# A change to a kernel

A Trainium2 kernel in raw Bass. Each change is traced through the code before it is run; then its result is given, and at the end why.

## The inputs

From the reference program:

~~~python
D_MODEL = 1024
BATCH = 1
SEQ = 512
DEPTH = 1
N_MEM = 256
D_MIX = D_MODEL
D_MLSTM = D_MIX // 2
N_MLSTM_HEADS = 4
MLSTM_HEAD_DIM = D_MLSTM // N_MLSTM_HEADS
MLSTM_CHUNK = 128
CONV_WIDTH = 5
D_GMLP = D_MIX - D_MLSTM
N_GMLP_GROUPS = 4
GMLP_GROUP_DIM = D_GMLP // N_GMLP_GROUPS
GMLP_CHUNK = 128
N_GATES = 4 * N_MLSTM_HEADS
PROJ_COLS = 4 * D_MLSTM + N_GATES + 2 * D_GMLP
N_XATTN_HEADS = 4
XATTN_HEAD_DIM = D_MODEL // N_XATTN_HEADS
N_EXPERT_GROUPS = 4
EXPERTS_PER_GROUP = 8
N_EXPERTS = N_EXPERT_GROUPS * EXPERTS_PER_GROUP
TOP_K_IN_GROUP = 2
D_EXPERT = D_MODEL // 2
MOE_BLOCK = 128
RMS_EPS = 1e-6
LN_EPS = 1e-5
NEG_INIT = -1e30
DEPTH_2 = 2
N_BRANCH = 4
BRANCH_WIDTH = 256
HEAD_DIM = 64
N_HEADS = BRANCH_WIDTH // HEAD_DIM
MLA_Q_RANK = 256
MLA_KV_RANK = 128
MLA_NOPE_DIM = 64
MLA_ROPE_DIM = 32
MLA_V_DIM = BRANCH_WIDTH // N_HEADS
ROPE_BASE = 10000.0
CONV_CH = BRANCH_WIDTH
CONV_WIDTH_2 = 31
FORGET_BIAS_INIT = 3.0
Q_BLOCK = 128
N_GROUPS = 4
TOP_K = 2
def setup_inputs(seed=0):
    out = dict(first_inputs(seed))
    for name, value in second_inputs(seed + 1).items():
        if name != "x":
            out[name + "_2"] = value
    return out
def setup_inputs(seed=0):
    import zlib
    import numpy as np
    out = dict(_drawn_inputs(seed))
    spreads = {}
    factors = {'conv_b': 4.621,
     'ln_v_b': 3.822,
     'b_rg': 3.634,
     'b_re': 4.284,
     'b_gate_2': 8.0,
     'b_forget_2': 64.0,
     'mla_q_norm_2': 8.0,
     'mla_kv_norm_2': 8.0,
     'conv_b_2': 5.443,
     'conv_ln_g_2': 8.0,
     'conv_ln_b_2': 7.07,
     'b_router_group_2': 6.294,
     'b_router_expert_2': 5.291}
    for name, (base, spread) in spreads.items():
        noise = np.random.default_rng([zlib.crc32(name.encode()), seed]).standard_normal(out[name].shape)
        drawn = base * np.exp(spread * noise) if base else spread * noise
        out[name] = jnp.asarray(drawn.astype(out[name].dtype))
    for name, factor in factors.items():
        out[name] = (out[name] * factor).astype(out[name].dtype)
    return out
~~~

## The kernel

This version passes the check below. Parts that the changes do not touch are left out, as marked.

~~~python
from contextlib import ExitStack
import numpy as np
import concourse.bass as bass
from concourse import mybir
from concourse.alu_op_type import AluOpType as ALU
P = 128
F32 = mybir.dt.float32
F32R = mybir.dt.float32r
HI, LO = 0, 1
I32 = mybir.dt.int32
U32 = mybir.dt.uint32
ACT = mybir.ActivationFunctionType
AX_X = mybir.AxisListType.X
BIG = 1e30
D = 1024
S = 512
DC = D // P
TT = S // P
# ... lines 19 to 25 left out
class Stage:
    def __init__(self, nc, name):
        self.nc, self.name, self.stack, self.sems = nc, name, ExitStack(), []
    def __enter__(self):
        return self
    def sb(self, name, shape, dtype=F32, side=None):
        return self.stack.enter_context(self.nc.sbuf_tensor(f"{self.name}_{name}", shape, dtype, side=side))
    def sem(self, name):
        handle = self.nc.alloc_semaphore(f"{self.name}_{name}")
        self.sems.append(handle)
        return handle
    def __exit__(self, kind, value, trace):
        if kind is None:
            self.nc.clear_and_free_semaphores(self.sems)
            self.nc.all_engine_barrier()
        self.stack.close()
        return False
class Chain:
    def __init__(self, engine, semaphore):
        self.engine, self.semaphore, self.count = engine, semaphore, 0
    def __call__(self, instruction):
        self.count += 1
        instruction.then_inc(self.semaphore, 1)
        self.engine.wait_ge(self.semaphore, self.count)
# ... lines 50 to 53 left out
        self.chunk, self.operands, self.rows, self.n, self.engine, self.out = chunk, operands, rows, n, engine, out
WIDTH = 256
FIRST = 4
def dense(nc, name, k, chunks, items, raw_ring=3, side=None, before=None, act_side=None, pe_side=None, banks=8,
          act_item=None, sp_side=None):
    ps = k["ps"]
# ... lines 60 to 71 left out
    with Stage(nc, name) as st:
        raw = st.sb("raw", [P, raw_ring, deepest, widest])
        w = st.sb("w", [P, 2, 2, deepest, widest], F32R)
        landed = [st.sem(f"weights_landed{i}") for i in range(raw_ring)]
# ... lines 76 to 81 left out
        emptied = {"act": st.sem("emptied_by_act"), "dve": st.sem("emptied_by_dve")}
# ... lines 83 to 95 left out
        with nc.Block() as block:
            @block.sync
            def _(sp):
                for c, dram in enumerate(chunks):
                    if c >= raw_ring:
                        wait_low(sp, c - raw_ring)
                    if c == 0:
                        for n in range(first):
                            span = slice(n * step, (n + 1) * step)
                            sp.dma_start(raw_of(0)[:, span], dram[:, span]).then_inc(first_landed[n], 16)
                    else:
                        sp.dma_start(raw_of(c), dram).then_inc(landed[c % raw_ring], 16)
                    if c == raw_ring - 1 and sp_side is not None:
                        sp_side(sp)
# ... lines 110 to 172 left out
            def _(dve):
# ... lines 174 to 188 left out
                for c in range(len(chunks)):
                    if c + 1 < len(chunks):
                        low(c + 1)
                    for i, it in enumerate(items):
                        if it.chunk == c and it.engine == "dve":
                            dve.wait_ge(bank_full, i + 1)
                            it.out(nc.vector, ps[0:it.rows, i % banks, 0:it.n]).then_inc(emptied["dve"], 1)
# ... lines 196 to 200 left out
def by_token(chunk, hT, t, a, b, engine, out, kc=DC):
    return Item(chunk, lambda w: [(hT[:, p, c, t * P:(t + 1) * P], w[:, q, c, a:b]) for c in range(kc) for p, q in PARTS],
                P, b - a, engine, out)
def by_feature(chunk, hT, a, engine, out, n=S, kc=DC):
    return Item(chunk, lambda w: [(w[:, p, c, a:a + P], hT[:, q, c, 0:n]) for c in range(kc) for p, q in PARTS],
                P, n, engine, out)
class TurnSplit:
    def __init__(self, nc, k, tiles, src, dst, n, factor=None, bias=None, spare=None):
        self.nc, self.k, self.tiles, self.src, self.dst, self.n, self.factor = nc, k, tiles, src, dst, n, factor
# ... lines 210 to 218 left out
        return self.k["ps"][:, self.reserved + c % (8 - self.reserved), 0:self.tiles * P]
    def turn(self, c):
        for t in range(self.tiles):
            last = self.nc.tensor.transpose(self.bank(c)[:, t * P:(t + 1) * P], self.src(t, c), self.k["ident"][:])
# ... lines 223 to 226 left out
    def high(self, act, c):
        act.wait_ge(self.full, c + 1)
        scale = 1.0 if self.factor is None else self.factor[:, c:c + 1]
        high = self.dst[:, HI, c, :]
        if self.bias is None:
            self.nc.scalar.activation(high, self.bank(c), ACT.Identity, scale=scale).then_inc(self.high_ready, 1)
# ... lines 233 to 238 left out
        self.nc.scalar.activation(high, self.bank(c), ACT.Identity, scale=scale, bias=bias).then_inc(self.high_ready, 1)
        act.wait_ge(self.high_ready, c + 1)
        self.nc.scalar.activation(self.spare[:, c, :], high, ACT.Identity, scale=-1.0, bias=bias).then_inc(self.away_ready, 1)
    def low(self, dve, c):
        vec = self.nc.vector
        low, high = self.dst[:, LO, c, :], self.dst[:, HI, c, :]
        if self.bias is not None and c % 2 == 1:
            dve.wait_ge(self.high_ready, c + 1)
            vec.tensor_tensor(low, self.spare[:, c, :], high, ALU.subtract).then_inc(self.low_ready, 1)
# ... lines 248 to 258 left out
        if self.factor is None:
            vec.tensor_tensor(low, self.bank(c), high, ALU.subtract).then_inc(self.low_ready, 1)
        else:
            vec.scalar_tensor_tensor(low, self.bank(c), self.factor[:, c:c + 1], high, ALU.mult,
                                     ALU.subtract).then_inc(self.low_ready, 1)
class Split:
    def __init__(self, nc, src, dst, factor):
        self.nc, self.src, self.dst, self.factor, self.n = nc, src, dst, factor, src.shape[1]
# ... lines 267 to 273 left out
    def high(self, act, c):
        self.nc.scalar.activation(self.dst[:, HI, c, :], self.src[:, c, :], ACT.Identity,
                                  scale=self.factor).then_inc(self.high_ready, 1)
    def low(self, dve, c):
        dve.wait_ge(self.high_ready, c + 1)
        self.nc.vector.scalar_tensor_tensor(self.dst[:, LO, c, :], self.src[:, c, :], self.factor,
                                            self.dst[:, HI, c, :], ALU.mult, ALU.subtract).then_inc(self.low_ready, 1)
def turn_split(nc, name, k, tiles, src, dst, n, factor=None, pe_side=None):
    turned = TurnSplit(nc, k, tiles, src, dst, n, factor)
    with Stage(nc, name) as st:
        turned.begin(st)
        with nc.Block() as block:
            @block.tensor
            def _(pe):
                turned.pe(pe)
                if pe_side is not None:
                    pe_side(pe)
            @block.scalar
            def _(act):
                for c in range(n):
                    turned.high(act, c)
            @block.vector
            def _(dve):
                for c in range(n):
                    turned.low(dve, c)
def plain(nc, out, gain=None):
    def f(eng, src):
        if eng is nc.scalar:
            return eng.activation(out, src, ACT.Identity, scale=1.0 if gain is None else gain)
        if gain is None:
# ... lines 304 to 347 stand in the diff
        self.column, self.mask, self.row, self.shift, self.add = column, mask, row, shift, add
def causal_units(mask, row=None):
    units = []
    for h in range(4):
        for i in range(TT):
            hi = (i + 1) * P
            units.append(Unit(h, i, 0, hi, h * TT + i, mask[:, S - P - i * P:S - P - i * P + hi], row and row(h)[:, 0:hi]))
    return units
def attention(nc, name, k, kind, units, query, key, value, out, dv, scale, branches=None, act_head=None, dve_head=None):
    ps, ident, vec, sca = k["ps"], k["ident"], nc.vector, nc.scalar
    U = len(units)
    late = 1 if kind in ("stick", "mlstm") else 0
    with Stage(nc, name) as st:
# ... lines 361 to 378 left out
        chain = st.sem("dve_chain")
        achain = st.sem("act_chain")
# ... lines 381 to 392 left out
        with nc.Block() as block:
            if branches is not None:
                @block.sync
                def _(sp):
                    branches.load_on(sp)
# ... lines 398 to 432 left out
            def _(act):
# ... lines 434 to 438 left out
                for n in range(steps):
# ... lines 440 to 442 left out
                    if n < U:
# ... lines 444 to 446 left out
                        if kind in ("softmax", "decayed"):
                            wait(act, t_full, n - 1)
                            src = buf(lg, n) if u.mask is not None else scores(n)
                            sca.activation(buf(pr, n), src, ACT.Exp, bias=nm[:, n:n + 1],
                                           scale=scale if kind == "softmax" else 1.0,
                                           accum_out=den[:, n:n + 1]).then_inc(w_ready, 1)
# ... lines 453 to 475 left out
            def _(dve):
# ... lines 477 to 479 left out
                for n in range(steps):
# ... lines 481 to 510 left out
                    if late and 0 <= m < U:
                        wait(dve, mid, m + 1)
                        if kind == "mlstm":
                            wait(dve, sc_full, m + 1)
                            wait(dve, t_full, m - 1)
                            vec.scalar_tensor_tensor(buf(pr, m), scores(m), scale, buf(tmp, m), ALU.mult, ALU.mult,
                                                     accum_out=den[:, m:m + 1]).then_inc(w_ready, 1)
# ... lines 518 to 530 left out
                    if 0 <= m < U:
# ... lines 532 to 538 left out
                        dst = out(u.head, u.tile)
# ... lines 540 to 579 left out
def start_up(nc, k, x, rows_of_x, h, columns, column_rows, loads, col):
    vec, sca = nc.vector, nc.scalar
    with Stage(nc, "up") as st:
        stats = st.sb("stats", [P, TT, D // 256, vec.BN_STATS_DIM])
        mv = st.sb("mv", [P, TT, vec.BN_AGGR_DIM])
        r = st.sb("r", [P, 5, TT])
        x_landed = [st.sem(f"x_landed{t}") for t in range(TT)]
        columns_landed, late_landed, made, chain, cleared, mean_ready, root_ready, factors_ready = (
# ... lines 588 to 591 left out
            def _(sp):
                for t in range(TT):
                    sp.dma_start(x[:, t, :], rows_of_x[t * P:(t + 1) * P]).then_inc(x_landed[t], 16)
                sp.dma_start(columns[:], column_rows).then_inc(columns_landed, 16)
                for dst, src in loads:
                    sp.dma_start(dst, src).then_inc(late_landed, 16)
                sp.wait_ge(late_landed, 16 * len(loads))
            @block.gpsimd
            def _(pool):
                make_constants(nc, k, pool, made)
# ... lines 602 to 627 left out
            def _(act):
                act.wait_ge(cleared, 1)
                sca.activation(r[:, 4, 0:1], r[:, 4, 1:2], ACT.Sqrt)
                for t in range(TT):
                    act.wait_ge(mean_ready, t + 1)
                    sca.activation(r[:, 1, t:t + 1], r[:, 0, t:t + 1], ACT.Sqrt).then_inc(root_ready, 1)
                    act.wait_ge(factors_ready, t + 1)
                    sca.activation(h[:, t, :], x[:, t, :], ACT.Identity, scale=r[:, 2, t:t + 1])
class ExpertRing:
    def __init__(self, nc, st, w_gate_up, w_down, ff, early):
        self.st, self.w_gate_up, self.w_down, self.ff = st, w_gate_up, w_down, ff
        self.n = 3 * 512 // ff
        self.gu, self.wd = {}, {}
        self.landed = [[st.sem(f"{m}_landed{s}") for m in ("gate_up", "down")] for s in range(self.n)]
# ... lines 642 to 676 left out
        self.both = st.sb("both", [P, TT, NE])
        self.loads = [(self.w[:, :, 0:NG], w_rg.rearrange("(c p) n -> p c n", p=P)),
                      (self.w[:, :, NG:], w_re.rearrange("(c p) n -> p c n", p=P)),
                      (self.bias[:, 0:NG], b_rg.partition_broadcast(P)), (self.bias[:, NG:], b_re.partition_broadcast(P))]
def moe(nc, name, k, x, rows_dram, scaled, gain, bias, ring, router, norm, alpha=1.0, finish=None):
# ... lines 682 to 687 left out
    ident, ps = k["ident"], k["ps"]
    y_dram = nc.dram_tensor(f"{name}_dram_y", [4 * S, D // 2], F32).ap()
    spare_dram = nc.dram_tensor(f"{name}_dram_spare", [5, SLOTS], F32).ap()
    with Stage(nc, name) as st:
# ... lines 692 to 700 left out
        hot, both, gpad, gmax, emax = router.hot, router.both, router.gpad, router.gmax, router.emax
# ... lines 702 to 724 left out
        chain = st.sem("dve_chain")
# ... lines 726 to 755 left out
        (centred, squared, mean_ready, root_ready, factors_ready, normed) = (
            st.sem(n) for n in ("centred", "squared", "mean_ready", "root_ready", "factors_ready", "normed"))
# ... lines 758 to 1132 left out
    def __init__(self, centre, eps, columns, rows, out=None):
        self.centre, self.eps, self.columns, self.rows, self.out = centre, eps, columns, rows, out
# ... lines 1135 to 1137 left out
        for name, width in sizes:
            self.at[name] = (n, n + width)
            n += width
        self.width = n
COLS = Columns([("g_mix", 8), ("g_xattn", 8), ("g_mem", 8), ("g_moe", 8), ("conv_w", 40), ("conv_b", 8), ("b_s", 4)]
# ... lines 1143 to 1149 left out
def mixer_one(nc, k, x, col, i):
    ps, vec, sca = k["ps"], nc.vector, nc.scalar
    H, DH = 4, P
    with Stage(nc, "mix") as sx:
# ... lines 1154 to 1158 left out
        with Stage(nc, "mixa") as sa:
# ... lines 1160 to 1167 left out
            chunks = [chunk_of(w, a, b) for a, b in spans]
            items = []
# ... lines 1170 to 1196 left out
            stats = sa.sb("stats", [P, TT, 2, vec.BN_STATS_DIM])
            mv = sa.sb("mv", [P, TT, vec.BN_AGGR_DIM])
# ... lines 1199 to 1207 left out
            BANKS = 5
# ... lines 1209 to 1215 left out
            def by_dve(dve, c, emptied):
# ... lines 1217 to 1284 left out
            def by_act(act, c):
                if c in (5, 6):
                    act.wait_ge(tapped, 20 * (c - 4))
                    for q in range(4 * (c - 5), 4 * (c - 4)):
                        last = sca.activation(qk[:, q, :], acc[:, q, :], ACT.Silu, bias=col("conv_b")[:, q:q + 1])
                    last.then_inc(silu_ready, 1)
                if c == 7:
                    link = Chain(act, act_chain)
                    act.wait_ge(f_ready, 1)
                    act.preload_act_table_set("natural_log_exp_and_others")
                    link(sca.activation(a_[:], f[:], ACT.Abs))
                    link(sca.activation(e_[:], a_[:], ACT.Exp, scale=-1.0))
                    sca.activation(l1[:], e_[:], ACT.Ln, bias=1.0).then_inc(ln_ready, 1)
                if c == 8:
                    act.wait_ge(mean_ready, 1)
                    sca.activation(root[:, 1], root[:, 0], ACT.Sqrt).then_inc(root_ready, 1)
            def by_pe(pe, n):
# ... lines 1302 to 1306 left out
                    nc.tensor.matmul(backward, k["after"][:], ls[:, :, 4:8], start=True, stop=False)
# ... lines 1308 to 1346 left out
            with Stage(nc, "mixg") as st:
                junk = st.sb("junk", [P, H, P])
                ss = st.sb("ss", [P, TT, 4, H])
                squared, mean_ready, root_ready, chain, act_chain = (
                    st.sem(n) for n in ("squared", "mean_ready", "root_ready", "dve_chain", "act_chain"))
                with nc.Block() as block:
                    @block.scalar
                    def _(act):
                        link = Chain(act, act_chain)
                        def root(t):
                            act.wait_ge(mean_ready, t + 1)
                            sca.activation(ss[:, t, 2], ss[:, t, 1], ACT.Sqrt).then_inc(root_ready, 1)
                        for t in range(TT):
                            for h in range(H):
                                last = sca.activation(junk[:, h], hs[:, t, h * P:(h + 1) * P], ACT.Square,
                                                      accum_out=ss[:, t, 0, h:h + 1])
                            link(last)
                            act.sem_inc(squared, 1)
                            if t:
                                root(t - 1)
                        root(TT - 1)
                    @block.vector
                    def _(dve):
                        link = Chain(dve, chain)
                        def mean(t):
                            dve.wait_ge(squared, t + 1)
                            vec.tensor_scalar(ss[:, t, 1], ss[:, t, 0], 1.0 / P, 1e-6, ALU.mult, ALU.add).then_inc(mean_ready, 1)
                        mean(0)
                        for t in range(TT):
                            if t + 1 < TT:
                                mean(t + 1)
                            dve.wait_ge(root_ready, t + 1)
                            link(vec.reciprocal(ss[:, t, 3], ss[:, t, 2]))
                            for h in range(H):
                                cs = slice(h * P, (h + 1) * P)
                                vec.scalar_tensor_tensor(y[:, t, cs], hs[:, t, cs], ss[:, t, 3, h:h + 1], o[:, t, cs],
                                                         ALU.mult, ALU.mult)
        project_onto(nc, "mixo", k, hT, i["w_out"][0], x, 1.0,
                     TurnSplit(nc, k, TT, lambda t, c: y[:, t, c * P:(c + 1) * P], hT, DC))
def project_onto(nc, name, k, hT, w, x, alpha, before):
    chunks = [chunk_of(w, a, a + WIDTH) for a in range(0, D, WIDTH)]
    items = []
    for c in range(D // WIDTH):
        for t in range(TT):
# ... lines 1391 to 1397 stand in the diff
    chunks = [chunk_of(w_dram, a, a + WIDTH) for a in range(0, D, WIDTH)]
    n_chunks, RAW = len(chunks), raw_ring
    step = DC // FIRST
    GROUP = 2 if first is None else TT
    before.reserve(GROUP)
    last_of = lambda c: (c + 1) * TT
    with Stage(nc, name) as st:
# ... lines 1405 to 1411 stand in the diff
        first_landed = [st.sem(f"first_landed{n}") for n in range(FIRST)]
        skip = 0 if first is None else 1
        raw_of = lambda c: raw[:, (c - skip) % RAW] if c >= skip else first[0]
        first_high_ready, first_low_ready = st.sem("first_high_ready"), st.sem("first_low_ready")
        (router_landed, high_ready, low_ready, bank_full, summed, chain, mean_ready, root_ready, factors_ready, normed,
         turned, out_by_act, out_by_dve, routed, logits_read, hot_ready, ranked) = (st.sem(n) for n in (
             "router_landed", "high_ready", "low_ready", "bank_full", "summed", "dve_chain", "mean_ready", "root_ready",
             "factors_ready", "normed", "turned", "out_by_act", "out_by_dve", "routed", "logits_read", "hot_ready", "ranked"))
# ... lines 1420 to 1430 left out
        both = router.both
        with nc.Block() as block:
            @block.sync
            def _(sp):
                def load(c):
                    if c == 0:
                        for n in range(FIRST):
                            span = slice(n * step, (n + 1) * step)
                            sp.dma_start(raw_of(0)[:, span], chunks[0][:, span]).then_inc(first_landed[n], 16)
                    else:
                        sp.dma_start(raw_of(c), chunks[c]).then_inc(landed[(c - skip) % RAW], 16)
                for c in range(skip, RAW + skip):
                    load(c)
                for dst, src in router.loads:
                    sp.dma_start(dst, src).then_inc(router_landed, 16)
# ... lines 1446 to 1459 left out
            def _(pe):
# ... lines 1461 to 1479 left out
                def route(t):
                    if t == 0:
                        pe.wait_ge(router_landed, 16 * len(router.loads))
# ... lines 1483 to 1492 left out
                    nc.tensor.matmul(rank[:, t, :], k["before"][:], both[:, t, :], start=t == 0, stop=False)
# ... lines 1494 to 1574 left out
            def _(dve):
# ... lines 1576 to 1581 left out
                def low(c):
                    dve.wait_ge(high_ready, c)
                    vec.tensor_tensor(w[:, c % 2, LO], raw_of(c), w[:, c % 2, HI], ALU.subtract).then_inc(low_ready, 1)
                def add(c, t):
# ... lines 1586 to 1593 left out
                    vec.scalar_tensor_tensor(xs, xs, alpha, ps[:, i % 8, 0:WIDTH], ALU.mult, ALU.add).then_inc(summed, 1)
                    dve.wait_ge(summed, i + 1)
                    link(vec.bn_stats(stats[:, t, c, :], xs))
                def factors(t):
                    at = slice(t, t + 1)
                    link(vec.bn_aggr(mv[:, t, :], stats[:, t]))
                    if bias is None:
                        link(vec.scalar_tensor_tensor(r[:, 4, at], mv[:, t, 0:1], mv[:, t, 0:1], mv[:, t, 1:2], ALU.mult, ALU.add))
                        vec.tensor_scalar(r[:, 0, at], r[:, 4, at], eps, None, ALU.add).then_inc(mean_ready, 1)
                    else:
                        vec.tensor_scalar(r[:, 0, at], mv[:, t, 1:2], eps, None, ALU.add).then_inc(mean_ready, 1)
                    dve.wait_ge(root_ready, t + 1)
                    if bias is None:
                        vec.reciprocal(r[:, 2, at], r[:, 1, at]).then_inc(factors_ready, 1)
                    else:
                        link(vec.reciprocal(r[:, 2, at], r[:, 1, at]))
                        vec.scalar_tensor_tensor(r[:, 3, at], mv[:, t, 0:1], -1.0, r[:, 2, at], ALU.mult, ALU.mult
                                                 ).then_inc(factors_ready, 1)
# ... lines 1612 to 1623 left out
                def choose(t):
# ... lines 1625 to 1630 left out
                    dve.sem_inc(logits_read, 1)
# ... lines 1632 to 1648 left out
                for c in range(n_chunks - 1):
# ... lines 1650 to 1652 left out
                for t in range(TT):
                    add(n_chunks - 1, t)
# ... lines 1655 to 1661 left out
def cross_attention(nc, k, x, col, i, router, ring, rows_dram):
    MT = i["mem"].shape[1] // P
    M = MT * P
    with Stage(nc, "xa") as sx:
        h = sx.sb("h", [P, TT, D])
        hT = sx.sb("hT", [P, 2, DC, S], F32R)
        with Stage(nc, "xb") as sb:
            qT = sb.sb("qT", [P, DC, S])
            kT = sb.sb("kT", [P, DC, M])
# ... lines 1671 to 1680 stand in the diff
            items = []
            eng = lambda n: "act" if n % 2 else "dve"
            for c in range(4):
                for j in range(2):
                    items.append(by_feature(c, hT, j * P, eng(j), plain(nc, qT[:, 2 * c + j, :])))
            for c in range(4):
                for j in range(2):
                    items.append(by_feature(4 + c, mT, j * P, eng(j), plain(nc, kT[:, 2 * c + j, :]), n=M))
            for c in range(4):
# ... lines 1690 to 1697 stand in the diff
                      lambda hd, t: [qT[:, 2 * hd + j, t * P:(t + 1) * P] for j in range(2)],
                      lambda hd, lo, hi: [kT[:, 2 * hd + j, lo:hi] for j in range(2)],
                      lambda hd, c: v[:, c, hd * 256:(hd + 1) * 256], lambda hd, t: h[:, t, hd * 256:(hd + 1) * 256],
                      256, 256 ** -0.5)
        project_route(nc, "xao", k, hT, i["w_o_x"][0], x, 1.0,
                      TurnSplit(nc, k, TT, lambda t, c: h[:, t, c * P:(c + 1) * P], hT, DC), router, ring, 1e-6,
                      lambda t: h[:, t % 2, :], h[:, 2:4, :].rearrange("p n (c s) -> p n c s", c=DC), col("g_moe"),
                      store=rows_dram, raw_ring=2)
class Rope:
    def __init__(self, nc, st, k):
# ... lines 1708 to 1710 left out
        self.chain, self.ready = st.sem("rope_chain"), st.sem("rope_ready")
    def angles(self, dve):
        vec, k, ang = self.nc.vector, self.k, self.ang
        two_pi = 2 * np.pi
        c1 = float(np.float32(round(two_pi * 256) / 256))
        c2 = float(np.float32(round((two_pi - c1) * 2 ** 20) / 2 ** 20))
        c3 = float(np.float32(two_pi - c1 - c2))
        shift = 12582912.0
        link = Chain(dve, self.chain)
        link(vec.tensor_copy(self.pf[:], k["positions"][:]))
        link(vec.tensor_tensor(ang[:, 0], self.pf[:].unsqueeze(2).to_broadcast([P, TT, 16]),
                               k["rows"]["inv_freq"].unsqueeze(1).to_broadcast([P, TT, 16]), ALU.mult))
        link(vec.tensor_scalar(ang[:, 1], ang[:, 0], float(1 / two_pi), shift, ALU.mult, ALU.add))
        link(vec.tensor_scalar(ang[:, 1], ang[:, 1], -shift, None, ALU.add))
        for c in (c1, c2, c3):
            link(vec.scalar_tensor_tensor(ang[:, 0], ang[:, 1], -c, ang[:, 0], ALU.mult, ALU.add))
        link(vec.tensor_scalar(ang[:, 0], ang[:, 0], float(np.float32(3.141592)), float(np.float32(-3.141592)),
                               ALU.min, ALU.max))
        link(vec.scalar_tensor_tensor(ang[:, 2], ang[:, 0], -1.0, ang[:, 0], ALU.mult, ALU.min))
        vec.tensor_scalar(ang[:, 3], ang[:, 2], float(np.pi / 2), None, ALU.add).then_inc(self.ready, 1)
    def sines(self, act):
        act.wait_ge(self.ready, 1)
        self.nc.scalar.activation(self.k["cs"][:, 0], self.ang[:, 3], ACT.Sin)
        self.nc.scalar.activation(self.k["cs"][:, 1], self.ang[:, 0], ACT.Sin)
def token_mixer(nc, name, k, x, col, i, l, router, ring, rows_dram, norm):
    ps, vec, sca = k["ps"], nc.vector, nc.scalar
    alpha = (2.0 * 2) ** 0.25
    H = 4
    with Stage(nc, name) as sx:
# ... lines 1740 to 1744 left out
        with Stage(nc, name + "a") as sa:
# ... lines 1746 to 1753 left out
            with Stage(nc, name + "v") as sc:
# ... lines 1755 to 1760 left out
                junk = sc.sb("junk", [P, 256])
                ss = sc.sb("ss", [P, 4, 2, TT])
                stats = sc.sb("stats", [P, TT, vec.BN_STATS_DIM])
                mv = sc.sb("mv", [P, TT, vec.BN_AGGR_DIM])
# ... lines 1765 to 1779 left out
                chunks = [chunk_of(w, a, b) for a, b in spans]
                eng = lambda n: "act" if n % 2 else "dve"
                items = []
# ... lines 1783 to 1810 left out
                BANKS = 5
                width = (256, 128)
# ... lines 1813 to 1829 left out
                def by_dve(dve, c, emptied):
# ... lines 1831 to 1893 left out
                def by_pe(pe, n):
# ... lines 1895 to 1930 left out
                def by_act(act, n, emptied):
# ... lines 1932 to 1983 left out
                        def _(sp):
                            branches.load_first(sp)
                        @block.tensor
                        def _(pe):
                            for j in range(2 * H):
                                src = (qf if j < H else kf)
                                for t in range(TT):
                                    last = nc.tensor.transpose(ps[0:96, j, t * P:(t + 1) * P], src[:, t, j % H, :], k["ident"][:])
                                last.then_inc(full, 1)
                        @block.scalar
                        def _(act):
                            for j in range(0, 2 * H, 2):
                                act.wait_ge(full, j + 1)
                                sca.activation(qkT[:, j, :], ps[0:96, j, :], ACT.Identity)
                        @block.vector
                        def _(dve):
                            for j in range(1, 2 * H, 2):
                                dve.wait_ge(full, j + 1)
                                vec.tensor_copy(qkT[:, j, :], ps[0:96, j, :])
# ... lines 2003 to 2008 left out
            with Stage(nc, name + "f") as sf:
# ... lines 2010 to 2025 left out
                with Stage(nc, name + "fs") as st:
                    summed = st.sem("summed")
                    r_ready, full = st.sem("r_ready"), st.sem("bank_full")
                    sums = ps[:, 4, 0:TT * 4].rearrange("p (t j) -> p t j", t=TT)
                    with nc.Block() as block:
                        @block.tensor
                        def _(pe):
                            nc.tensor.matmul(sums, k["upto"][:], logs[:, 3], start=True, stop=False)
                            for u in range(1, TT):
                                last = nc.tensor.matmul(sums[:, u:TT], k["ones"][:], logs[:, 3, 0:TT - u],
                                                        start=False, stop=u == TT - 1)
                            last.then_inc(summed, 1)
                            branches.pe_steps(pe, branches.next["pe"] + 1)
                            pe.wait_ge(r_ready, 1)
                            for j in range(4):
                                for t in range(TT):
                                    last = nc.tensor.matmul(ps[:, j, t * P:(t + 1) * P], r[:, t, j:j + 1].to_broadcast([P, P]),
                                                            k["ident"][:], start=True, stop=True)
                                last.then_inc(full, 1)
                        @block.scalar
                        def _(act):
                            for j in range(0, 4, 2):
                                act.wait_ge(full, j + 1)
                                sca.activation(rows[:, j, :], ps[:, j, :], ACT.Identity)
                        @block.vector
                        def _(dve):
                            dve.wait_ge(summed, 1)
                            vec.tensor_scalar(r[:], sums, -1.0, None, ALU.mult).then_inc(r_ready, 1)
                            for j in range(1, 4, 2):
                                dve.wait_ge(full, j + 1)
                                vec.tensor_copy(rows[:, j, :], ps[:, j, :])
# ... lines 2057 to 2067 left out
class GatedBranches:
    ORDER = (2, 0, 1, 3)
    RAW, SPLIT = 3, 2
# ... lines 2071 to 2081 left out
        self.landed = [st.sem(f"{name}_landed{n}") for n in range(self.RAW)]
# ... lines 2083 to 2092 left out
        self.act_chain = st.sem(name + "_act_chain")
# ... lines 2094 to 2110 left out
        ps, nc = self.k["ps"], self.nc
# ... lines 2112 to 2134 left out
    def high(self, act, u):
        act.wait_ge(self.landed[u % self.RAW], 32 * (u // self.RAW + 1))
        if u >= self.SPLIT:
            act.wait_ge(self.proj_full, u - self.SPLIT + 1)
        self.nc.scalar.copy(self.w[:, u % self.SPLIT, HI], self.raw[:, u % self.RAW]).then_inc(self.high_ready, 1)
    def low(self, dve, u):
        dve.wait_ge(self.high_ready, u + 1)
        self.nc.vector.tensor_tensor(self.w[:, u % self.SPLIT, LO], self.raw[:, u % self.RAW],
                                     self.w[:, u % self.SPLIT, HI], ALU.subtract).then_inc(self.low_ready, 1)
# ... lines 2144 to 2147 left out
    def act_steps(self, act, pieces):
        until = sum(part == 1 for u, part in self.order[:pieces])
        for u in range(self.next["act"], until):
# ... lines 2151 to 2155 left out
            if u in self.by_log:
                for out, src, func, kw in ((sg, z, ACT.Exp, dict(scale=-1.0, bias=self.minus_b[:, g:g + 1])),
                                           (sg, sg, ACT.Ln, dict(bias=1.0))):
                    self.act_chained += 1
                    sca.activation(out, src, func, **kw).then_inc(self.act_chain, 1)
                    act.wait_ge(self.act_chain, self.act_chained)
                sca.activation(sg, sg, ACT.Exp, scale=-1.0).then_inc(self.gate_ready, 1)
            else:
                sca.activation(sg, z, ACT.Tanh, scale=0.5, bias=self.half_b[:, g:g + 1]).then_inc(self.gate_ready, 1)
        self.next["act"] = max(until, self.next["act"])
    def dve_steps(self, dve, pieces):
        until = sum(part == 2 for u, part in self.order[:pieces])
        vec = self.nc.vector
        def link(instruction):
            self.chained += 1
            instruction.then_inc(self.dve_chain, 1)
            dve.wait_ge(self.dve_chain, self.chained)
        for u in range(self.next["dve"], until):
            sg, dst = self.sg[:, u % 2, :], self.merged[:, u % 8, :]
# ... lines 2175 to 2178 left out
            if u < 8:
                vec.scalar_tensor_tensor(dst, sg, *form).then_inc(self.merged_ready, 1)
            else:
                link(vec.scalar_tensor_tensor(self.gp[:], sg, *form))
                vec.tensor_tensor(dst, dst, self.gp[:], ALU.add).then_inc(self.merged_ready, 1)
# ... lines 2184 to 2187 left out
    def turn_branch(self, name, ys):
        turn_split(self.nc, name, self.k, TT, lambda t, c: ys[:, t, c * P:(c + 1) * P], self.yT, 2,
                   pe_side=lambda pe: self.pe_steps(pe, self.next["pe"] + 1))
    def finish(self, next_raw, next_dram, next_landed):
        self.begin()
        with self.nc.Block() as block:
            @block.sync
            def _(sp):
                sp.dma_start(next_raw, next_dram).then_inc(next_landed, 16)
                self.load_on(sp)
            @block.tensor
            def _(pe):
                self.pe_steps(pe, 3 * self.units)
            @block.scalar
            def _(act):
                for u in range(self.target, self.units):
                    self.splits(act, "high", 3 * u)
                    self.act_steps(act, 3 * u + 3)
            @block.vector
            def _(dve):
                for u in range(self.target, self.units):
                    self.splits(dve, "low", 3 * u)
                    self.dve_steps(dve, 3 * u + 3)
def program(nc, i, out, dump=None):
    with ExitStack() as ctx:
        ps = ctx.enter_context(nc.psum_tensor("ps", [P, 8, 512], F32))
        with Stage(nc, "all") as st:
            x = st.sb("x", [P, TT, D])
            k = constants(nc, st, ps)
            columns = st.sb("columns", [P, COLS.width])
# ... lines 2218 to 2221 left out
            k["rows"] = {"gate_b": small[:, 0:16], "inv_freq": small[:, 16:32], "b_forget0": small[:, 32:36],
                         "b_forget1": small[:, 36:40]}
            col = lambda n: columns[:, COLS.at[n][0]:COLS.at[n][1]]
            def row(n):
                a, b = ROWS_.at[n]
                return i["rows"][a:b].partition_broadcast(P)
# ... lines 2228 to 2233 stand in the diff
                w_sT = s1.sb("w_sT", [P, 4, P])
                k["mask_ge"] = s1.sb("mask_ge", [P, 2 * S - P])
                k["after"] = s1.sb("after", [P, P])
                g_head = s1.sb("g_head", [P, 512])
                ln_v = s1.sb("ln_v", [P, 2, 512])
                loads = [(k["rows"][n], row(n)) for n in k["rows"]] + [
                    (k["positions"][:], i["positions"]), (w_sT[:], i["w_sT"]), (g_head[:], row("g_head")),
                    (ln_v[:, 0], row("ln_v_g")), (ln_v[:, 1], row("ln_v_b"))]
                k["start_up"] = lambda h: start_up(nc, k, x, i["x"][0], h, columns, i["columns"], loads, col)
                k["w_sT"], k["ln_v"] = w_sT, ln_v
                k["rows"]["g_head"] = g_head[:]
                mixer_one(nc, k, x, col, i)
            dump and dump("mix", x)
            with Stage(nc, "m3") as s3:
                router = Router(s3, i["w_rg"][0], i["b_rg"][0], i["w_re"][0], i["b_re"][0])
                rows_dram = nc.dram_tensor("e0_dram_rows", [S, D], F32).ap()
                ring = ExpertRing(nc, s3, i["w_gate_up"][0], i["w_down"][0], 512, 3)
                cross_attention(nc, k, x, col, i, router, ring, rows_dram)
                dump and dump("xa", x)
                ring.place(ring.late)
                norm = Norm(False, 1e-6, (col("g_final"),), (gain_row("g_final"),))
                moe(nc, "e0", k, x, rows_dram, False, col("g_moe"), None, ring, router, norm)
            dump and dump("first", x)
            for l in range(2):
                with Stage(nc, f"r{l}") as sr:
                    router = Router(sr, i["w_router_group_2"][l], i["b_router_group_2"][l], i["w_router_expert_2"][l],
                                    i["b_router_expert_2"][l])
                    rows_dram = nc.dram_tensor(f"e{l + 1}_dram_rows", [S, D], F32).ap()
                    ring = ExpertRing(nc, sr, i["w_exp_gate_up_2"][l], i["w_exp_down_2"][l], 256, 5)
                    token_mixer(nc, f"t{l}", k, x, col, i, l, router, ring, rows_dram, norm)
                    dump and dump(f"tm{l}", x)
                    ring.place(ring.late)
                    norm = Norm(True, 1e-5, () if l else (col("ln2_g0"), col("ln2_b0")),
                                (gain_row(f"ln2_g{l}"), gain_row(f"ln2_b{l}")), out[0] if l else None)
                    moe(nc, f"e{l + 1}", k, x, rows_dram, True, col(f"ln1_g{l}"), col(f"ln1_b{l}"), ring, router, norm,
                        (2.0 * 2) ** 0.25, (gain_row(f"ln1_g{l}"), gain_row(f"ln1_b{l}")))
                dump and dump(f"ln{l}2", x)
def columns_of(inputs):
    def cols_(v):
        return v.reshape(-1, P).T
    parts = {"g_mix": cols_(inputs["g_mix"]), "g_xattn": cols_(inputs["g_xattn"]), "g_mem": cols_(inputs["g_mem"]),
# ... lines 2275 to 2278 left out
        for n, src in (("b_gate", "b_gate_2"), ("q_norm", "mla_q_norm_2"), ("kv_norm", "mla_kv_norm_2"),
                       ("conv_w2", "conv_w_2"), ("conv_b2", "conv_b_2"), ("ln_g2", "conv_ln_g_2"), ("ln_b2", "conv_ln_b_2"),
                       ("ln1_g", "ln1_g_2"), ("ln1_b", "ln1_b_2")):
            parts[f"{n}{l}"] = cols_(inputs[src][l])
    return np.ascontiguousarray(np.concatenate([parts[n] for n in COLS.at], axis=1))
def rows_of(inputs):
    parts = {"gate_b": inputs["gate_b"][0], "g_head": inputs["g_head"][0], "ln_v_g": inputs["ln_v_g"][0],
# ... lines 2286 to 2288 left out
        for n, src in (("b_forget", "b_forget_2"), ("ln1_g", "ln1_g_2"), ("ln1_b", "ln1_b_2"), ("ln2_g", "ln2_g_2"),
                       ("ln2_b", "ln2_b_2")):
# ... lines 2291 to 2295 left out
def by_partition(w):
    layers, experts, rows, width = w.shape
# ... lines 2298 to 2322 left out
~~~

## The check

Each version is built for the chip and then run in the instruction-level simulator with its race detector on. The run must end, and the outputs must be finite and agree with the reference within bounds. A version can fail by a data race, a semaphore race, a deadlock, NaN or inf, wrong values, a read of memory that it has not written, or a refusal by the build. The simulator fills memory that was never written with NaN and refuses most reads of bytes that still belong to an earlier tile.

## Change 1, to the kernel above

~~~diff
--- before.py
+++ after.py
@@ -304,44 +304,6 @@
             return eng.tensor_copy(out, src)
         return eng.tensor_scalar(out, src, gain, None, ALU.mult)
     return f
-def rms_rows(nc, name, parts, eps, loads=()):
-    with Stage(nc, name) as st:
-        junk = st.sb("junk", [P, max(width for _, _, _, width in parts)])
-        ss = [st.sb(f"ss{n}", [P, 4, tiles]) for n, (_, _, tiles, _) in enumerate(parts)]
-        squared, mean_ready, root_ready, chain = (st.sem(n) for n in ("squared", "mean_ready", "root_ready", "dve_chain"))
-        act_chain, landed = st.sem("act_chain"), st.sem("landed")
-        with nc.Block() as block:
-            @block.sync
-            def _(sp):
-                for dst, src in loads:
-                    sp.dma_start(dst, src).then_inc(landed, 16)
-                if loads:
-                    sp.wait_ge(landed, 16 * len(loads))
-            @block.scalar
-            def _(act):
-                link = Chain(act, act_chain)
-                for n, (x, h, tiles, width) in enumerate(parts):
-                    for t in range(tiles):
-                        link(nc.scalar.activation(junk[:, 0:width], x(t), ACT.Square, accum_out=ss[n][:, 0, t:t + 1]))
-                act.sem_inc(squared, 1)
-                act.wait_ge(mean_ready, 1)
-                for n in range(len(parts)):
-                    last = nc.scalar.activation(ss[n][:, 2], ss[n][:, 1], ACT.Sqrt)
-                last.then_inc(root_ready, 1)
-            @block.vector
-            def _(dve):
-                link = Chain(dve, chain)
-                dve.wait_ge(squared, 1)
-                for n, (x, h, tiles, width) in enumerate(parts):
-                    last = nc.vector.tensor_scalar(ss[n][:, 1], ss[n][:, 0], 1.0 / width, eps, ALU.mult, ALU.add)
-                last.then_inc(mean_ready, 1)
-                dve.wait_ge(root_ready, 1)
-                for n in range(len(parts)):
-                    last = nc.vector.reciprocal(ss[n][:, 3], ss[n][:, 2])
-                link(last)
-                for n, (x, h, tiles, width) in enumerate(parts):
-                    for t in range(tiles):
-                        nc.vector.tensor_scalar(h(t), x(t), ss[n][:, 3, t:t + 1], None, ALU.mult)
 class Unit:
     def __init__(self, head, tile, lo, hi, column, mask=None, row=None, shift=None, add=False):
         self.head, self.tile, self.lo, self.hi = head, tile, lo, hi
@@ -1391,7 +1353,12 @@
             xs = x[:, t, c * WIDTH:(c + 1) * WIDTH]
             items.append(by_token(c, hT, t, 0, WIDTH, "dve", lambda eng, src, xs=xs: eng.scalar_tensor_tensor(
                 xs, xs, alpha, src, ALU.mult, ALU.add)))
-    dense(nc, name, k, chunks, items, before=before)
+    vec, sums = nc.vector, k["sums"]
+    def by_dve(dve, c, emptied):
+        dve.wait_ge(emptied["dve"], TT * (c + 1))
+        for t in range(TT):
+            vec.bn_stats(sums[:, t, c, :], x[:, t, c * WIDTH:(c + 1) * WIDTH])
+    dense(nc, name, k, chunks, items, before=before, side=by_dve)
 def project_route(nc, name, k, hT, w_dram, x, alpha, before, router, ring, eps, rows, turned_rows, gain, bias=None,
                   store=None, raw_ring=3, residual=None, first=None):
     ps, vec, sca = k["ps"], nc.vector, nc.scalar
@@ -1405,7 +1372,7 @@
         raw = st.sb("raw", [P, RAW, DC, WIDTH])
         w = st.sb("w", [P, 2, 2, DC, WIDTH], F32R)
         ring.place(ring.early)
-        stats = st.sb("stats", [P, TT, n_chunks, vec.BN_STATS_DIM])
+        stats = k["sums"]
         mv = st.sb("mv", [P, TT, vec.BN_AGGR_DIM])
         r = router.r
         landed = [st.sem(f"weights_landed{n}") for n in range(RAW)]
@@ -1671,10 +1638,81 @@
             v = sb.sb("v", [P, MT, D])
             mT = sb.sb("mT", [P, 2, DC, M], F32R)
             m = sb.sb("m", [P, MT, D])
-            rms_rows(nc, "xan", [(lambda t: x[:, t, :], lambda t: h[:, t, :], TT, D)], 1e-6,
-                     [(m[:], i["mem"][0].rearrange("(t p) d -> p t d", p=P))])
-            rms_rows(nc, "xam", [(lambda t: m[:, t, :], lambda t: m[:, t, :], MT, D)], 1e-6)
-            turn_split(nc, "xat", k, MT, lambda t, c: m[:, t, c * P:(c + 1) * P], mT, DC, col("g_mem"))
+            vec, sca, ps = nc.vector, nc.scalar, k["ps"]
+            m_landed = sb.sem("m_landed")
+            with Stage(nc, "xan") as st:
+                mv = st.sb("mv", [P, TT, vec.BN_AGGR_DIM])
+                r = st.sb("r", [P, 4, TT])
+                chain, mean_ready, root_ready, factors_ready = (
+                    st.sem(n) for n in ("dve_chain", "mean_ready", "root_ready", "factors_ready"))
+                with nc.Block() as block:
+                    @block.sync
+                    def _(sp):
+                        sp.dma_start(m[:], i["mem"][0].rearrange("(t p) d -> p t d", p=P)).then_inc(m_landed, 16)
+                    @block.scalar
+                    def _(act):
+                        act.wait_ge(mean_ready, 1)
+                        sca.activation(r[:, 2], r[:, 1], ACT.Sqrt).then_inc(root_ready, 1)
+                        act.wait_ge(factors_ready, 1)
+                        for t in range(TT // 2, TT):
+                            sca.activation(h[:, t, :], x[:, t, :], ACT.Identity, scale=r[:, 3, t:t + 1])
+                    @block.vector
+                    def _(dve):
+                        link = Chain(dve, chain)
+                        for t in range(TT):
+                            last = vec.bn_aggr(mv[:, t, :], k["sums"][:, t])
+                        link(last)
+                        link(vec.tensor_tensor(r[:, 0], mv[:, :, 0], mv[:, :, 0], ALU.mult))
+                        vec.scalar_tensor_tensor(r[:, 1], r[:, 0], 1e-6, mv[:, :, 1], ALU.add, ALU.add).then_inc(mean_ready, 1)
+                        dve.wait_ge(root_ready, 1)
+                        vec.reciprocal(r[:, 3], r[:, 2]).then_inc(factors_ready, 1)
+                        dve.wait_ge(factors_ready, 1)
+                        for t in range(TT // 2):
+                            vec.tensor_scalar(h[:, t, :], x[:, t, :], r[:, 3, t:t + 1], None, ALU.mult)
+            junk = sb.sb("junk", [P, D])
+            mf = sb.sb("mf", [P, 4, MT])
+            m_low_ready = sb.sem("m_low_ready")
+            (m_squared, m_mean_ready, m_root_ready, m_scaled, m_turned, m_high_ready, m_chain, m_act_chain) = (
+                sb.sem(n) for n in ("m_squared", "m_mean_ready", "m_root_ready", "m_scaled", "m_turned", "m_high_ready",
+                                    "m_chain", "m_act_chain"))
+            BANKS = 4
+            m_bank = lambda c: ps[:, BANKS + c // 2, c % 2 * M:(c % 2 + 1) * M]
+            g_mem = col("g_mem")
+            def m_by_pe(pe, n):
+                if n == 3:
+                    pe.wait_ge(m_scaled, 1)
+                    for c in range(DC):
+                        for t in range(MT):
+                            last = nc.tensor.transpose(m_bank(c)[:, t * P:(t + 1) * P], m[:, t, c * P:(c + 1) * P], k["ident"][:])
+                    last.then_inc(m_turned, 1)
+            def m_by_act(act, c):
+                if c == 0:
+                    link = Chain(act, m_act_chain)
+                    act.wait_ge(m_landed, 16)
+                    for t in range(MT):
+                        link(sca.activation(junk[:], m[:, t, :], ACT.Square, accum_out=mf[:, 0, t:t + 1]))
+                    act.sem_inc(m_squared, 1)
+                    act.wait_ge(m_mean_ready, 1)
+                    sca.activation(mf[:, 2], mf[:, 1], ACT.Sqrt).then_inc(m_root_ready, 1)
+                if c == 1:
+                    act.wait_ge(m_turned, 1)
+                    for c_ in range(DC):
+                        sca.activation(mT[:, HI, c_, :], m_bank(c_), ACT.Identity, scale=g_mem[:, c_:c_ + 1]).then_inc(m_high_ready, 1)
+            def m_by_dve(dve, c):
+                if c == 0:
+                    link = Chain(dve, m_chain)
+                    dve.wait_ge(m_squared, 1)
+                    vec.tensor_scalar(mf[:, 1], mf[:, 0], 1.0 / D, 1e-6, ALU.mult, ALU.add).then_inc(m_mean_ready, 1)
+                    dve.wait_ge(m_root_ready, 1)
+                    link(vec.reciprocal(mf[:, 3], mf[:, 2]))
+                    for t in range(MT):
+                        last = vec.tensor_scalar(m[:, t, :], m[:, t, :], mf[:, 3, t:t + 1], None, ALU.mult)
+                    last.then_inc(m_scaled, 1)
+                if c == 1:
+                    for c_ in range(DC):
+                        dve.wait_ge(m_high_ready, c_ + 1)
+                        vec.scalar_tensor_tensor(mT[:, LO, c_, :], m_bank(c_), g_mem[:, c_:c_ + 1], mT[:, HI, c_, :], ALU.mult,
+                                                 ALU.subtract).then_inc(m_low_ready, 1)
             wq, wkv = i["w_q_x"][0], i["w_kv_x"][0]
             chunks = [chunk_of(wq, a, a + WIDTH) for a in range(0, D, WIDTH)]
             chunks += [chunk_of(wkv, a, a + WIDTH) for a in range(0, 2 * D, WIDTH)]
@@ -1690,8 +1728,19 @@
                 for t in range(MT):
                     items.append(by_token(8 + c, mT, t, 0, WIDTH, eng(t), plain(nc, v[:, t, c * WIDTH:(c + 1) * WIDTH])))
             rope = Rope(nc, sb, k)
-            dense(nc, "xaw", k, chunks, items, side=lambda dve, c, emptied: rope.angles(dve) if c == 0 else None,
-                  act_side=lambda act, c: rope.sines(act) if c == 1 else None,
+            def by_dve(dve, c, emptied):
+                m_by_dve(dve, c)
+                if c == 1:
+                    rope.angles(dve)
+            def by_act(act, c):
+                m_by_act(act, c)
+                if c == 2:
+                    rope.sines(act)
+            def by_pe(pe, n):
+                m_by_pe(pe, n)
+                if n == 7:
+                    pe.wait_ge(m_low_ready, DC)
+            dense(nc, "xaw", k, chunks, items, side=by_dve, act_side=by_act, pe_side=by_pe, banks=BANKS,
                   before=TurnSplit(nc, k, TT, lambda t, c: h[:, t, c * P:(c + 1) * P], hT, DC, col("g_xattn")))
             units = [Unit(hd, t, 0, M, hd * TT + t) for hd in range(4) for t in range(TT)]
             attention(nc, "xaa", k, "softmax", units,
@@ -2228,6 +2277,7 @@
             def gain_row(n):
                 a, b = ROWS_.at[n]
                 return i["rows"][a:b]
+            k["sums"] = st.sb("sums", [P, TT, D // WIDTH, nc.vector.BN_STATS_DIM])
             k["half_b_gate"] = st.sb("half_b_gate", [P, 64])
             k["minus_b_gate"] = st.sb("minus_b_gate", [P, 2 * (DC + 1)])
             with Stage(nc, "m1") as s1:
~~~

### Trace

**Step 1. The hunks in order.**
- `rms_rows` is deleted, with semaphores `squared`, `mean_ready`, `root_ready`, `chain`, `landed`.
- `project_onto` gains a VectorE side that writes `k["sums"][:, t, c, :]` by `bn_stats`.
- `project_route` takes `stats = k["sums"]`.
- `cross_attention` rebuilds `xan` from `k["sums"]`. The memory's normalisation, turn and split move into sides of the `xaw` dense, with `junk`, `mf`, nine `m_` semaphores, `m_bank` in PSUM banks 4 to 7, and `banks=BANKS` with BANKS = 4.
- `rope.angles` moves to c == 1 and `rope.sines` to c == 2.
- `program` allocates `sums` [P, 4, 4, BN_STATS_DIM] in stage `all`.

**Step 2. Removed callers.** The three removed calls are `xan`, `xam` and `xat`. No printed line still calls `rms_rows`; unprinted lines cannot be checked. The wait on the load of `m` went with it, and step 5 finds its substitute.

**Step 3. Sums in `project_onto`.** Is x final when `bn_stats` reads it? The items of chunk c are all "dve", TT = 4 of them, each ending `then_inc(emptied["dve"], 1)`. The side waits `emptied["dve"] >= TT * (c + 1)`: 4 at c = 0, 8 at c = 1, 16 at c = 3. With the side run after the chunk's items, the count is reached by exactly those updates. The call site of the side is in lines left out (196 to 200 follow the item loop). All 16 pieces `sums[:, t, c, :]` get written, each 256 columns of x. The block and stage end, with `all_engine_barrier`, before `xan` reads them. The later `project_route` rewrites them chunk by chunk, with n_chunks = 4, matching the shape. `link` in `add` and `bn_aggr` stand as before.

**Step 4. The new `xan`.** VectorE aggregates four tiles; `link(last)` waits for the fourth, and VectorE's queue is in order. Then r0 = mean², linked; r1 = (r0 + 1e-6) + var, the mean square plus eps, raises `mean_ready` to 1. ScalarE takes the root into r2, `root_ready` = 1; VectorE's reciprocal to r3 raises `factors_ready` to 1. Both engines wait for that 1 before scaling: VectorE tiles 0 and 1, ScalarE tiles 2 and 3. All four rows of h are written by disjoint writers, and the stage barrier precedes `xaw`. The value is the old one, algebraically. No unordered pair here.

**Step 5. Arrival of m.** The DMA is issued in `xan` and nothing there waits for it. `m_landed` belongs to `sb`, so the exit of `xan` does not clear it. The first reader is ScalarE in `m_by_act(0)`, after `act.wait_ge(m_landed, 16)`. VectorE reads and rewrites m after `m_squared`, which is raised only after `link` has waited for both squares. PE reads m after `m_scaled`, put on the second of MT = 2 in-order scalings. Closed by these waits.

**Step 6. `mf` and `junk`.** The accumulator outputs mf[:, 0, 0:2] are written before `m_squared`; mean, root and reciprocal each cross on their own semaphore or `link`. Successive writes of `junk` are linked. `junk` is allocated after `xan` closes, so it may reuse that stage's freed bytes, with a barrier between.

**Step 7. Can the sides deadlock?** Items 0,1 are chunk 0; 2,3 chunk 1; 6,7 chunk 3; item 8 first uses mT. Taking `n` as the item index (the call is in lines left out), PE at n = 3 needs `m_scaled`, from VectorE's side 0, which needs ScalarE's side 0; these need only items 0 and 1. Side 1 on ScalarE needs `m_turned`, which PE gives at n = 3; VectorE's side 1 follows ScalarE. At n = 7 PE waits for `m_low_ready` = 8, from side 1. Each arrow leads to an earlier piece of work, so no cycle appears. The sines at c = 2 follow the angles at c = 1.

**Step 8. Banks 4 to 7 before the turn.** `TurnSplit` used these banks for hT. Item 0 contracts over every c and both parts of hT, so those bank reads must end before it ends; the transposes at n = 3 come later in PE's order. Items now use banks 0 to 3 only. No collision between items and `m_bank`.

**Step 9. Layout of `m_bank`.** M = 256, so c = 0 is bank 4 columns 0:256 and c = 1 is bank 4 columns 256:512; c = 6 and 7 share bank 7. All sixteen transposes finish before `m_turned`, so PE is not a party. Can ScalarE and VectorE meet in one bank? ScalarE runs `for c_ in range(DC)` with one wait before the loop, raising `m_high_ready` by one each trip. VectorE waits `m_high_ready >= c_ + 1`, then reads `m_bank(c_)`.

First trip: ScalarE ends c = 0, count 1. VectorE starts reading bank 4 columns 0:256, while ScalarE goes on to bank 4 columns 256:512. No wait holds ScalarE until VectorE's read ends; `m_low_ready` is waited on only by PE. Middle trip: at c = 4, VectorE reads bank 6 while ScalarE reads bank 6 for c = 5. Last pair: c = 6 and 7 in bank 7. At odd c the next ScalarE read is in another bank.

The columns are disjoint and both accesses are reads. The Trainium skill's PSUM page says that is no protection: ScalarE read with VectorE read on one bank and quadrant raises the collision error at disjoint columns too, and can return wrong data. The old `xat` gave each c its own bank, so its one-step overlap was always across banks. Here all four quadrants coincide, at four places.

**Step 10. mT, space and the remainder.** PE's wait for 8 low results also covers the high ones, which VectorE had observed. The operands copy the form of `TurnSplit`: one PSUM tensor input, a [P, 1] scalar in SBUF, float32r output. `junk` adds 4 KiB and `sums` 384 bytes; the total cannot be formed from the printed lines.

**Step 11. Weighing.** The ordering of values by semaphores holds everywhere traced, and values should agree. The standing fault is the unordered ScalarE and VectorE reading of one PSUM bank in side 1. The overlap is the ordinary timing, since VectorE is released just as ScalarE moves to the neighbouring half. What remains open is whether the check counts read against read as a bank conflict; the hardware does. The forecast is a PSUM bank conflict.

Verdict before the run: it fails with a data race (chance of passing: 40 in 100).

### Result

The version failed with a data race.

~~~text
PsumBankConflict: PSUM bank conflict (core 0): DVE READ(ps) and the earlier Activation READ(ps) both use PSUM bank 4, partitions 0-31, and nothing orders them: the earlier instruction is Activation instruction #239 and engine DVE is only synchronized with Activation instructions through #238.
Prior Instruction I-4500 : ACT Activation out=[dt.float32r@xb_mT_set+256:[[4096, 128], [1, 256]]] in=[dt.float32@ps_set+2304:[[4096, 128], [1, 256]], 0, dt.float32@all_columns_set+17:[[346, 128], [1, 1]], 0] func=ActivationFunctionType.Identity  update:S[xb_m_high_ready]++1
Current Instruction I-4599 : DVE TensorScalarPtr wait:S[xb_m_high_ready]>=1 out=[dt.float32r@xb_mT_set+2048:[[4096, 128], [1, 256]]] in=[dt.float32@ps_set+2048:[[4096, 128], [1, 256]], dt.float32@all_columns_set+16:[[346, 128], [1, 1]], dt.float32r@xb_mT_set:[[4096, 128], [1, 256]]] op0=AluOpType.mult reverse0=False op1=AluOpType.subtract reverse1=False apply_transpose=False is_tensor_scalar_addr=False is_scalar_tensor_tensor=True is_tensor_tensor_scan=False negate_second_output=False  update:S[xb_m_low_ready]++1
~~~

## Trying a fix

Step 9 already found this fault, at its first trip: VectorE I-4599 reads bank 4 at ps+2048 for c_ = 0, while ScalarE #239 (I-4500) reads ps+2304 for c_ = 1. ScalarE must wait for `m_low_ready` before each odd `c_`; that guards all four shared banks.

~~~diff
--- before.py
+++ after.py
@@ -1698,4 +1698,6 @@
                     act.wait_ge(m_turned, 1)
                     for c_ in range(DC):
+                        if c_ % 2:
+                            act.wait_ge(m_low_ready, c_)
                         sca.activation(mT[:, HI, c_, :], m_bank(c_), ACT.Identity, scale=g_mem[:, c_:c_ + 1]).then_inc(m_high_ready, 1)
             def m_by_dve(dve, c):
~~~

At c_ = 1, 3, 5, 7 the count c_ means VectorE has finished c_ - 1, the other reader of that bank; its read of c_ still follows `m_high_ready`. The new risk is a deadlock, as ScalarE now waits inside side 1 on VectorE's side 1. VectorE reached I-4599 knowing ScalarE only through #238, so entering that side likely needs nothing later from ScalarE. A later fault, hidden by the early stop, remains possible. Chance of passing: 87 in 100.

The patched version passed the check.

The run confirms that the added wait orders the paired reads and brings no deadlock in the check; the patched version was not run on a chip. It cures the fault and gives up the overlap of ScalarE's odd read with VectorE's even read of that bank. "ScalarE must wait" is too strong: VectorE could instead wait for ScalarE's odd read. "Likely needs nothing later" was drawn from the message; the lines of `dense` that order the sides are left out.

## Why change 1 failed

The rule comes from the PSUM page of the Trainium skill: two engines conflict on one bank × quadrant, reads against reads and disjoint columns included. Before the change, the `xat` turn likely kept neighbouring chunks in different banks, since `TurnSplit.bank` steps by one bank per chunk. On a chip nothing keeps the two reads apart: by that page, reads that do overlap raise `PSUM_COLLISION`, and the colliding readers mostly get wrong data.

The trace in hindsight. The forecast was right. Step 9 decided it, and its four places (banks 4 to 7) recount correctly. Step 1's "nine `m_` semaphores" holds only with `m_landed` left aside: `m_low_ready` and the eight in the tuple make nine, and `m_landed` is a tenth. Its list of deleted semaphores omits `act_chain`. Steps 3, 7 and 8 rest partly on left-out lines of `dense` and `TurnSplit`, as does step 9's remark on `xat`'s banks; step 10's 384 bytes assumes an unprinted BN_STATS_DIM of 6. The result settles step 11's doubt: the check does count read against read. The patched version leaves the rest of the change as it was and passes, which agrees with the steps that found no fault.

To carry over. When a change packs two tiles into one PSUM bank, check that a wait orders every two accesses by different engines (TensorE, ScalarE, VectorE) to the same bank and quadrant, counting two reads of disjoint columns as a conflict.
